# A change to a kernel

A Trainium2 kernel in Tile. Each change is traced through the code before it is run; then its result is given, and at the end why.

## The inputs

From the reference program:

~~~python
D_MODEL = 2048
BATCH = 1
SEQ = 256
DEPTH = 2
N_A_LAYERS = DEPTH // 2
N_B_LAYERS = DEPTH - N_A_LAYERS
CONV_WIDTH = 31
N_HEADS = 16
HEAD_DIM = D_MODEL // N_HEADS
D_FF = -(-(8 * D_MODEL) // (3 * 256)) * 256
BRANCHES = ((128, 1), (512, 4), (2048, 16))
BLOCK = 128
RMS_EPS = 1e-6
LN_EPS = 1e-5
kernel_name = "yoco_conformer_dilated_alibi"
_drawn_inputs = setup_inputs
def setup_inputs(seed: int = 0) -> dict:
    key = jax.random.key(seed)
    ks = jax.random.split(key, 24)
    D, F, W = D_MODEL, D_FF, CONV_WIDTH
    def dense(k, shape, fan_in):
        return jax.random.normal(k, shape, jnp.float32) * (fan_in ** -0.5)
    def gain(k, shape):
        return 1.0 + 0.02 * jax.random.normal(k, shape, jnp.float32)
    def bias(k, shape):
        return 0.02 * jax.random.normal(k, shape, jnp.float32)
    return {
        "x": jax.random.normal(ks[0], (BATCH, SEQ, D), jnp.float32),
        "a_norm_g": gain(ks[1], (N_A_LAYERS, D)),
        "conv_w1": dense(ks[2], (N_A_LAYERS, D, 2 * D), D),
        "conv_b1": bias(ks[3], (N_A_LAYERS, 2 * D)),
        "conv_dw": dense(ks[4], (N_A_LAYERS, W, D), W),
        "conv_dw_b": bias(ks[5], (N_A_LAYERS, D)),
        "conv_ln_g": gain(ks[6], (N_A_LAYERS, D)),
        "conv_ln_b": bias(ks[7], (N_A_LAYERS, D)),
        "conv_w2": dense(ks[8], (N_A_LAYERS, D, D), D),
        "conv_b2": bias(ks[9], (N_A_LAYERS, D)),
        "kv_norm_g": gain(ks[10], (D,)),
        "w_k": dense(ks[11], (D, D), D),
        "w_v": dense(ks[12], (D, D), D),
        "b_norm_g": gain(ks[13], (N_B_LAYERS, D)),
        "w_q": dense(ks[14], (N_B_LAYERS, D, D), D),
        "w_o": dense(ks[15], (N_B_LAYERS, D, D), D),
        "ffn_norm_g": gain(ks[16], (DEPTH, D)),
        "ffn_w_gate": dense(ks[17], (DEPTH, D, F), D),
        "ffn_w_up": dense(ks[18], (DEPTH, D, F), D),
        "ffn_w_down": dense(ks[19], (DEPTH, F, D), F),
        "final_norm_g": gain(ks[20], (D,)),
    }
def setup_inputs(seed=0):
    import zlib
    import numpy as np
    out = dict(_drawn_inputs(seed))
    spreads = {}
    factors = {'a_norm_g': 3.868,
     'conv_b1': 3.753,
     'conv_ln_g': 3.528,
     'conv_ln_b': 4.124,
     'kv_norm_g': 7.289,
     'b_norm_g': 8.0,
     'ffn_norm_g': 3.105,
     'final_norm_g': 2.864}
    for name, (base, spread) in spreads.items():
        noise = np.random.default_rng([zlib.crc32(name.encode()), seed]).standard_normal(out[name].shape)
        drawn = base * np.exp(spread * noise) if base else spread * noise
        out[name] = __import__('jax').numpy.asarray(drawn.astype(out[name].dtype))
    for name, factor in factors.items():
        out[name] = (out[name] * factor).astype(out[name].dtype)
    return out
~~~

## The kernel

This version passes the check below.

~~~python
from contextlib import ExitStack, nullcontext
import numpy as np
import concourse.bass as bass
import concourse.tile as tile
from concourse import mybir
from concourse._compat import with_exitstack
F32 = mybir.dt.float32
F32R = mybir.dt.float32r
AF = mybir.ActivationFunctionType
ALU = mybir.AluOpType
AX = mybir.AxisListType
PSUM = bass.MemoryType.PSUM
P = 128
D = 2048
S = 256
DT = D // P
F = 5632
FT = F // P
NH = 16
TAPS = 31
PAD = TAPS - 1
RMS_EPS = 1e-6
LN_EPS = 1e-5
SCALE = P ** -0.5
SLOPES = [2.0 ** (-8.0 * (h + 1) / NH) for h in range(NH)]
BRANCHES = ((128, 1), (512, 4), (2048, 16))
GK, NB = 4, 256
GKV, NBV = 2, 512
RAW, AHEAD = 4, 2
NATIVE = 4
TAPS_OF = [(6, 0)] * 14 + [(6, 0), (3, 16)]
_VEC = {}
_NV = 0
for _n, _w in (("a_g", DT), ("b1", 2 * DT), ("dw", DT * TAPS), ("dw_b", DT), ("ln_g", DT), ("ln_b", DT),
               ("b2", DT), ("kv_g", DT), ("b_g", DT), ("f0_g", DT), ("f1_g", DT), ("eps", 2)):
    _VEC[_n] = _NV
    _NV += _w
C_ONES, C_ID, C_DIST, C_CNT = 0, P, 2 * P, 5 * P
_NC = 8 * P
def _constants():
    c = np.zeros((P, _NC), np.float32)
    c[:, C_ONES:C_ONES + P] = 1.0 / D
    c[:, C_ID:C_ID + P] = np.eye(P, dtype=np.float32)
    p = np.arange(P)[:, None]
    k = np.arange(P)[None, :]
    for i, (qo, ko) in enumerate(((0, 0), (P, 0), (P, P))):
        dist = (p + qo) - (k + ko)
        cnt = np.zeros((P, P), np.float32)
        for window, dil in BRANCHES:
            cnt += (dist >= 0) & (dist % dil == 0) & (dist <= window)
        c[:, C_DIST + i * P:C_DIST + (i + 1) * P] = np.where(cnt > 0, dist, 1e30)
        c[:, C_CNT + i * P:C_CNT + (i + 1) * P] = cnt
    return c
FIRST, LINE = 16512, 512
def _up(n, k):
    return -(-n // k) * k
def _bc(ap, n):
    return ap.unsqueeze(1).broadcast_to([ap.shape[0], n, ap.shape[1]])
@with_exitstack
def trunk(ctx: ExitStack, tc: tile.TileContext, xT, vec, const, w1, w2, wk, wv, wq, wo, wg0, wu0, wd0, wg1, wu1, wd1, fing, out):
    nc = tc.nc
    fp = ctx.enter_context(tc.tile_pool(name="fp", bufs=1))
    vecs = fp.tile([P, _NV], F32, name="vecs")
    small = {n: [fp.tile([P, 8], F32, name=f"{n}{i}") for i in range(k)] for n, k in (("table", 2), ("rstdn", 1), ("den", 3), ("m", 2), ("ss", 2))}
    turn = dict.fromkeys(small, 0)
    used_b = _up(4 * _NV, 32) + 32 * sum(map(len, small.values()))
    fp.tile([P, (_up(FIRST + used_b, LINE) - FIRST - used_b) // 4], F32, name="fill")
    def little(name, n):
        i = turn[name]
        turn[name] = (i + 1) % len(small[name])
        return small[name][i][:, 0:n]
    cp = ctx.enter_context(tc.tile_pool(name="cp", bufs=1))
    rp = ctx.enter_context(tc.tile_pool(name="rp", bufs=1))
    wp = ctx.enter_context(tc.tile_pool(name="wp", bufs=1))
    sp = ctx.enter_context(tc.tile_pool(name="sp", bufs=2))
    cst = cp.tile([P, _NC], F32, name="cst")
    nc.scalar.dma_start(vecs[:, 0:3 * DT], vec[:, 0:3 * DT])
    ones = cst[:, C_ONES:C_ONES + P]
    ident = cst[:, C_ID:C_ID + P]
    rms_eps, ln_eps = (vecs[:, _VEC["eps"] + i:_VEC["eps"] + i + 1] for i in range(2))
    distm = cst[:, C_DIST:C_DIST + 3 * P]
    cnt = cst[:, C_CNT:C_CNT + 3 * P]
    def v(name, i, n=1):
        o = _VEC[name] + i
        return vecs[:, o:o + n]
    hT = rp.tile([P, DT, S], F32, name="hT")
    def new_x(pool, name, n=DT):
        return pool.tile([P, n, 2, S], F32R, name=name)
    blocks = []
    def plan(w, u, kt_n, gk=GK):
        blocks.extend((w, u, g, gk) for g in range(kt_n // gk))
    for u in range(DT):
        plan(w1, u, DT)
    for g in range(DT // GK):
        blocks.extend((w2, u, g, GK) for u in range(2))
    for u in range(2, DT // 2):
        plan(w2, u, DT)
    for wg, wu, wd in ((wg0, wu0, wd0), (wg1, wu1, wd1)):
        for u in range(FT // 2):
            plan(wg, u, DT)
            plan(wu, u, DT)
        if wd is wd1:
            for c in range(D // NBV):
                plan(wd, c, FT, GKV)
        else:
            for u in range(DT // 2):
                plan(wd, u, FT)
            for c in range(D // NBV):
                plan(wv, c, DT, GKV)
            for w in (wk, wq, wo):
                for u in range(DT // 2):
                    plan(w, u, DT)
    ready = []
    used = [0]
    conv_pool = []
    def emit_block():
        i = len(ready)
        w, u, g, gk = blocks[i]
        shape = [P, gk, GK * NB // gk]
        native = NATIVE if g == 0 and (w is w1 or w is w2 and u < 2) else 0
        if native:
            raw = conv_pool[0].tile(shape, F32, name="rawn", bufs=2)
        else:
            raw = wp.tile(shape, F32, name="raw", bufs=RAW)
        hi = lo = None
        if native < gk:
            hi = wp.tile(shape, F32R, name="whi", bufs=AHEAD + 1)
            lo = wp.tile(shape, F32R, name="wlo", bufs=AHEAD + 1)
        src = w[u, g].rearrange("p (k n) -> p k n", k=gk)
        step = gk if i >= DT // GK else 1 if i == 0 else 2
        for s in range(0, gk, step):
            if i < DT // GK:
                load_x(GK * g + s, step)
            part = slice(s, s + step)
            nc.sync.dma_start(raw[:, part, :], src[:, part, :])
            part = slice(max(s, native), s + step)
            if part.start < part.stop:
                nc.scalar.copy(hi[:, part, :], raw[:, part, :])
                eng = nc.gpsimd if (w is w1 and i >= 6) or (w is w2 and u < 2 and (u, g) in ((0, 1), (1, 1), (0, 2))) else nc.vector
                eng.tensor_tensor(out=lo[:, part, :], in0=raw[:, part, :], in1=hi[:, part, :].bitcast(F32), op=ALU.subtract)
        ready.append((raw, hi, lo))
        if i == DT // GK - 1:
            x_loaded()
    def next_block(w, u, g, ahead=AHEAD):
        i = used[0]
        used[0] += 1
        assert blocks[i][:3] == (w, u, g)
        while len(ready) < min(len(blocks), i + 1 + ahead):
            emit_block()
        return ready[i]
    queue = []
    def later(n, fn):
        queue.append([n, fn])
    def tick():
        for e in queue:
            e[0] -= 1
        for e in [e for e in queue if e[0] < 0]:
            queue.remove(e)
            e[1]()
    def flush():
        while queue:
            tick()
    one = ctx.enter_context(tc.tile_pool(name="one", bufs=1, space=PSUM))
    psum = []
    narrow_first = [False]
    def block(bk, x, hi, lo, tiles, kt_n):
        def wide():
            for kt, j, m, ws in tiles:
                nc.tensor.matmul(bk[:, m, :, :], hi[:, j, ws], x[:, kt, :, :], start=kt == 0, stop=kt == kt_n - 1 and m_last,
                                 skip_group_check=True)
        def narrow():
            for kt, j, m, ws in tiles:
                nc.tensor.matmul(bk[:, m, 0, :], lo[:, j, ws], x[:, kt, 0, :], start=False, stop=kt == kt_n - 1 and not m_last,
                                 skip_group_check=True)
        m_last = narrow_first[0] and tiles[0][0] > 0
        for fn in (narrow, wide) if m_last else (wide, narrow):
            fn()
        narrow_first[0] = not m_last
    def bank2():
        return psum[-1].tile([P, 2, 2, S], F32, name="pp", bufs=2)
    def aux(shape):
        return psum[-1].tile(shape, F32, name="aux", bufs=3 if len(psum) > 1 else 5)
    def project(w, u, kt_n, x, xf=None):
        bk = psum[-1].tile([P, 2, S], F32, name="pp", bufs=2) if xf is not None else bank2()
        for g in range(kt_n // GK):
            raw, hi, lo = next_block(w, u, g)
            tiles = [(g * GK + j, j, m, slice(m * P, (m + 1) * P)) for j in range(GK) for m in range(2)]
            if xf is not None:
                for kt, j, m, ws in tiles:
                    first, last = kt == 0, kt == kt_n - 1
                    if kt < NATIVE:
                        passes = ((raw, xf[:, j, :]),)
                    else:
                        passes = ((hi, x[:, kt, 0, :]), (hi, x[:, kt, 1, :]), (lo, x[:, kt, 0, :]))
                    for i, (a, b) in enumerate(passes):
                        nc.tensor.matmul(bk[:, m, :], a[:, j, ws], b, start=first and m == 0 and i == 0,
                                         stop=last and i == len(passes) - 1, skip_group_check=True)
            else:
                block(bk, x, hi, lo, tiles, kt_n)
            tick()
        return bk
    def project_pair(w, xf, x, bks):
        parts = [next_block(w, u, 0, 0)[0] for u in range(2)]
        for s in range(0, GK, 2):
            for bk, raw in zip(bks, parts):
                for kt in (s, s + 1):
                    for m in range(2):
                        nc.tensor.matmul(bk[:, m, 0, :], raw[:, kt, m * P:(m + 1) * P], xf[:, kt, :], start=kt == 0, stop=False,
                                         skip_group_check=True)
            yield
        for g in range(1, DT // GK):
            for u, bk in enumerate(bks):
                hi, lo = next_block(w, u, g, 0)[1:]
                tiles = [(g * GK + j, j, m, slice(m * P, (m + 1) * P)) for j in range(GK) for m in range(2)]
                for wide in ((True, False), (False, True))[u]:
                    for kt, j, m, ws in tiles:
                        if not wide:
                            nc.tensor.matmul(bk[:, m, 0, :], lo[:, j, ws], x[:, kt, 0, :], start=False, stop=False, skip_group_check=True)
                        else:
                            nc.tensor.matmul(bk[:, m, :, :], hi[:, j, ws], x[:, kt, :, :], start=False, stop=kt == DT - 1,
                                             skip_group_check=True)
                yield
    def project_nat(w, c, x, kt_n=DT, done=None):
        n = kt_n // GKV
        held = AHEAD + 1 if done else 0
        if done:
            outs = [aux([P, NBV]) for _ in range(2)]
        else:
            bk = bank2()
            outs = [bk[:, t, :, :].rearrange("p a b -> p (a b)") for t in range(2)]
        def tiles(hi, lo, g, j, t):
            kt = g * GKV + j
            o = outs[t]
            ts = slice(t * P, (t + 1) * P)
            nc.tensor.matmul(o, x[:, kt, 0, ts], hi[:, j, :], start=kt == 0, stop=False)
            nc.tensor.matmul(o, x[:, kt, 0, ts], lo[:, j, :], start=False, stop=False)
            nc.tensor.matmul(o, x[:, kt, 1, ts], hi[:, j, :], start=False, stop=kt == kt_n - 1)
        for g in range(n - held):
            hi, lo = next_block(w, c, g)[1:]
            for j in range(GKV):
                for t in range(2):
                    tiles(hi, lo, g, j, t)
            tick()
        last = []
        for t in range(2) if done else ():
            for g in range(n - held, n):
                if t == 0:
                    last.append(next_block(w, c, g)[1:])
                for j in range(GKV):
                    tiles(*last[g - n + held], g, j, t)
            done(t, outs[t])
        return outs
    def collect(bk, pool, name, bufs):
        t = pool.tile([P, 2, S], F32, name=name, bufs=bufs)
        nc.scalar.copy(t, bk[:, :, 1, :])
        nc.vector.tensor_tensor(out=t, in0=bk[:, :, 0, :], in1=t, op=ALU.add)
        return t
    def split_scaled(x, i, g):
        nc.scalar.activation(x[:, i, 0, :], hT[:, i, :], AF.Identity, scale=g)
        nc.vector.scalar_tensor_tensor(out=x[:, i, 1, :], in0=hT[:, i, :], scalar=g, in1=x[:, i, 0, :].bitcast(F32),
                                       op0=ALU.mult, op1=ALU.subtract)
    def table(func, ins):
        with tc.issue_after(ins):
            nc.scalar.activation(little("table", 1), ones[:, 0:1], func)
    class Norm:
        def __init__(self):
            self.acc = sp.tile([P, 2, S], F32, name="sqacc", bufs=2)
            self.n = 0
        def add(self, pair, square=nc.scalar, add=nc.gpsimd):
            sq = sp.tile([P, 2, S], F32, name="sq") if self.n else self.acc
            if square is nc.scalar:
                nc.scalar.activation(sq, pair, AF.Square)
            else:
                square.tensor_tensor(out=sq, in0=pair, in1=pair, op=ALU.mult)
            if self.n:
                add.tensor_tensor(out=self.acc, in0=self.acc, in1=sq, op=ALU.add)
            self.n += 1
        def rstd(self):
            st = aux([P, S])
            for i in range(2):
                nc.tensor.matmul(st, ones, self.acc[:, i, :], start=i == 0, stop=i == 1)
            r = sp.tile([P, S], F32, name="rstd")
            nc.scalar.activation(r, st, AF.Sqrt, bias=rms_eps)
            nc.vector.reciprocal(r, r)
            self.r = r
        def rstd_nat(self):
            st = aux([P, 2])
            for t in range(2):
                for i in range(2):
                    nc.tensor.matmul(st[:, t:t + 1], self.acc[:, i, t * P:(t + 1) * P], ones[:, 0:1], start=i == 0, stop=i == 1)
            r = little("rstdn", 2)
            nc.scalar.activation(r, st, AF.Sqrt, bias=rms_eps)
            nc.vector.reciprocal(r, r)
            self.rn = r
    def residual(bk, u, bias, norm):
        h2 = hT[:, 2 * u:2 * u + 2, :]
        if bias is None:
            nc.vector.tensor_tensor(out=h2, in0=bk[:, :, 0, :], in1=h2, op=ALU.add)
        else:
            for i in range(2):
                nc.vector.scalar_tensor_tensor(out=h2[:, i, :], in0=bk[:, i, 0, :], scalar=v(bias, 2 * u + i), in1=h2[:, i, :],
                                               op0=ALU.add, op1=ALU.add)
        nc.vector.tensor_tensor(out=h2, in0=bk[:, :, 1, :], in1=h2, op=ALU.add)
        norm.add(h2)
    def out_proj(w, kt_n, x, bias, g, first=()):
        nx = new_x(rp, "x")
        norm = Norm()
        for u in range(DT // 2):
            residual(first[u] if u < len(first) else project(w, u, kt_n, x), u, bias, norm)
            for i in (2 * u, 2 * u + 1):
                split_scaled(nx, i, v(g, i))
        return nx, norm
    x = new_x(rp, "x")
    norm = Norm()
    with tc.tile_pool(name="cv", bufs=1) as cv, tc.tile_pool(name="cvu", bufs=1) as cvu:
        conv_psum = ExitStack()
        psum.append(conv_psum.enter_context(tc.tile_pool(name="psc", bufs=1, space=PSUM)))
        conv_pool.append(cv)
        cT = cv.tile([P, DT, S], F32, name="cT")
        xf = cv.tile([P, NATIVE, S], F32, name="xf")
        diag = cv.tile([P, TAPS_OF[-1][1], P], F32, name="diag", tag="z")
        up = cvu.tile([P, DT, PAD + S], F32, name="up")
        nc.gpsimd.memset(up[:, :, 0:PAD], 0.0)
        warm = little("table", 1)
        nc.scalar.activation(warm, up[:, 0, 0:1], AF.Identity)
        def load_x(kt, n):
            nc.sync.dma_start(hT[:, kt:kt + n, :], xT[:, kt:kt + n, :])
            for j in range(kt, kt + n):
                if j < NATIVE:
                    nc.vector.tensor_scalar(out=xf[:, j, :], in0=hT[:, j, :], scalar1=v("a_g", j), scalar2=None, op0=ALU.mult)
                else:
                    split_scaled(x, j, v("a_g", j))
        def x_loaded():
            nc.sync.dma_start(cst, const)
            nc.sync.dma_start(vecs[:, 3 * DT:], vec[:, 3 * DT:])
            for j in range(0, DT, 2):
                norm.add(hT[:, j:j + 2, :], *((nc.gpsimd, nc.gpsimd) if j < DT // 2 else (nc.scalar, nc.vector)))
        shift = None
        def glu(bk, j):
            nc.vector.tensor_tensor(out=bk, in0=bk, in1=_bc(norm.r, 2), op=ALU.mult)
            gate = cv.tile([P, S], F32, name="gate", bufs=2)
            sigmoid = nc.scalar.activation(gate, bk[:, 0, :], AF.Sigmoid, bias=v("b1", DT + j))
            nc.vector.scalar_tensor_tensor(out=up[:, j, PAD:], in0=bk[:, 1, :], scalar=v("b1", j), in1=gate, op0=ALU.add, op1=ALU.mult)
            return sigmoid.ins
        n_diag = TAPS_OF[-1][1]
        def set_diag(k):
            nc.scalar.activation(diag[:, k, :], ident, AF.Copy, scale=v("dw", (DT - 1) * TAPS + k))
        def conv(j):
            n_pool, n_pe = TAPS_OF[j]
            n_vec = TAPS - n_pool - n_pe
            acc = [aux([P, S]) for _ in range(3 if n_pe else 2)]
            parts = []
            leaves = 0
            def tap(k):
                return up[:, j, k:k + S], v("dw", j * TAPS + k)
            def on_pe():
                for k in range(n_pe):
                    nc.tensor.matmul(acc[2], diag[:, k, :], tap(k)[0], start=k == 0, stop=k == n_pe - 1)
            def on_vector(k, i):
                win, w = tap(k)
                if i < 2:
                    nc.scalar.activation(acc[i], win, AF.Copy, scale=w)
                else:
                    nc.vector.scalar_tensor_tensor(out=acc[i % 2], in0=win, scalar=w, in1=acc[i % 2], op0=ALU.mult, op1=ALU.add)
            def products(lo, hi):
                for k in range(lo, hi):
                    if k % 4 == 0:
                        parts.append(cv.tile([P, 4, S], F32, name="prod", bufs=3))
                    dst = parts[-1][:, k % 4, :]
                    if k == n_pool:
                        nc.scalar.activation(dst, shift, AF.Copy, scale=-1.0)
                    else:
                        win, w = tap(TAPS - n_pool + k)
                        if k == 0:
                            i = nc.scalar.activation(dst, win, AF.Identity, scale=w, bias=v("dw_b", j))
                        else:
                            i = nc.scalar.activation(dst, win, AF.Copy, scale=w)
                        last_product[:] = [i.ins]
            def step(n):
                if n == 0:
                    nonlocal leaves
                    leaves = n_pool + (shift is not None)
                if n == 0 and n_pe:
                    on_pe()
                vector = [i for i in range(n_vec) if i * 4 // n_vec == n]
                if n_pe:
                    for i in vector:
                        on_vector(n_pe + i, i)
                if n < 2:
                    products(*((0, 4) if n == 0 else (4, leaves)))
                if not n_pe:
                    for i in vector:
                        on_vector(n_pe + i, i)
                a = parts[0]
                if n == 2:
                    for q in range(4, leaves, 4):
                        m = min(4, leaves - q)
                        nc.gpsimd.tensor_tensor(out=a[:, 0:m, :], in0=a[:, 0:m, :], in1=parts[q // 4][:, 0:m, :], op=ALU.add)
                    for m in (2, 1):
                        nc.gpsimd.tensor_tensor(out=a[:, 0:m, :], in0=a[:, 0:m, :], in1=a[:, m:2 * m, :], op=ALU.add)
                if n == 3:
                    for i, b in enumerate(acc):
                        nc.vector.tensor_tensor(out=cT[:, j, :], in0=b, in1=cT[:, j, :] if i else a[:, 0, :], op=ALU.add)
            return step
        def set_shift():
            nonlocal shift
            st = aux([P, S])
            nc.tensor.matmul(st, ones, cT[:, 0, :], start=True, stop=True)
            shift = cv.tile([P, S], F32, name="shift")
            nc.scalar.activation(shift, st, AF.Copy, scale=float(DT))
        last_product = []
        st = one.tile([P, 2, S], F32, name="st", tag="one")
        left = []
        sqa = []
        def stats(j):
            if j in (0, DT - 3, DT - 2, DT - 1):
                sq = cv.tile([P, S], F32, name=f"sq{j}", bufs=1)
                nc.scalar.activation(sq, cT[:, j, :], AF.Square)
                if j == 0:
                    sqa.append(sq)
            else:
                sq = cv.tile([P, S], F32, name="sq", bufs=2)
                nc.scalar.activation(sq, cT[:, j, :], AF.Square)
                nc.gpsimd.tensor_tensor(out=sqa[0], in0=sqa[0], in1=sq, op=ALU.add)
            nc.tensor.matmul(st[:, 0, :], ones, cT[:, j, :], start=j == 0, stop=j == DT - 1, skip_group_check=True)
            if j == DT - 3:
                nc.tensor.matmul(st[:, 1, :], ones, sqa[0], start=False, stop=False, skip_group_check=True)
            if j >= DT - 3:
                nc.tensor.matmul(st[:, 1, :], ones, sq, start=False, stop=j == DT - 1, skip_group_check=True)
        for j in range(DT):
            bk = project(w1, j, DT, x, xf)
            if j == 0:
                norm.rstd()
                later(6, set_shift)
                later(8, lambda: nc.gpsimd.tensor_tensor(out=cT[:, 0:2, :], in0=cT[:, 0:2, :], in1=_bc(shift, 2), op=ALU.subtract))
            with tc.high_priority():
                sigmoid = glu(bk, j)
            step = conv(j)
            for n in range(4):
                later(n, lambda step=step, n=n: step(n))
            if 4 <= j < 13:
                with tc.issue_after(sigmoid):
                    for k in range((j - 4) * n_diag // 9, (j - 3) * n_diag // 9):
                        set_diag(k)
            if j < DT - 3:
                later(12, lambda j=j: stats(j))
            else:
                left.append(j)
        flush()
        table(AF.Sqrt, last_product[-1])
        for _ in range(3):
            emit_block()
        for j in left:
            stats(j)
        conv_psum.close()
        psum.append(ctx.enter_context(tc.tile_pool(name="ps", bufs=1, space=PSUM)))
        z = cv.tile([P, DT, 2, S], F32R, name="z", tag="z")
        bks = [bank2(), bank2()]
        pair = project_pair(w2, cT, z, bks)
        with tc.manual_schedule(engines={mybir.EngineType.Activation, mybir.EngineType.DVE, mybir.EngineType.Pool}):
            mu = cv.tile([P, S], F32, name="mu")
            rl = sp.tile([P, S], F32, name="rstd")
            groups = [(0, 1), (1, 1)] + [(j, 2) for j in range(2, DT, 2)]
            def centred(j, n, eng, m):
                c2 = cT[:, j:j + n, :]
                eng.tensor_tensor(out=c2, in0=c2, in1=_bc(m, n), op=ALU.subtract)
            def scaled(j, n):
                c2 = cT[:, j:j + n, :]
                nc.vector.tensor_tensor(out=c2, in0=c2, in1=_bc(st[:, 1, :], n), op=ALU.mult)
                for q in range(j, j + n):
                    nc.scalar.activation(cT[:, q, :], cT[:, q, :], AF.Silu, bias=v("ln_b", q), scale=v("ln_g", q))
            def parted(j, n):
                nc.vector.tensor_copy(z[:, j:j + n, 0, :], cT[:, j:j + n, :])
                nc.vector.tensor_tensor(out=z[:, j:j + n, 1, :], in0=cT[:, j:j + n, :], in1=z[:, j:j + n, 0, :].bitcast(F32), op=ALU.subtract)
            nc.scalar.activation(rl, st[:, 0, :], AF.Square)
            nc.scalar.copy(mu, st[:, 0, :])
            centred(*groups[0], nc.vector, st[:, 0, :])
            nc.vector.tensor_tensor(out=rl, in0=st[:, 1, :], in1=rl, op=ALU.subtract)
            nc.scalar.activation(rl, rl, AF.Sqrt, bias=ln_eps)
            centred(*groups[1], nc.vector, st[:, 0, :])
            for j, n in groups[5:]:
                centred(j, n, nc.gpsimd, mu)
            nc.vector.reciprocal(st[:, 1, :], rl)
            for i, (j, n) in enumerate(groups):
                if 2 <= i < 5:
                    centred(j, n, nc.vector, st[:, 0, :])
                scaled(j, n)
                if j in (1, 2):
                    next(pair)
                if j >= 8:
                    parted(j - 4, 2)
                if j == 10:
                    next(pair)
                    next(pair)
            emit_block()
            parted(12, 2)
            next(pair)
            parted(14, 2)
            next(pair)
            emit_block()
            emit_block()
            next(pair)
            next(pair)
            parted(0, 2)
            parted(2, 2)
        x, norm = out_proj(w2, DT, z, "b2", "f0_g", bks)
    silu = []
    def ffn_hidden(ff, wg, wu, x, norm):
        hid = new_x(ff, "hid", FT)
        for u in range(FT // 2):
            if u == 0:
                later(1, norm.rstd)
            bg = project(wg, u, DT, x)
            t = collect(bg, ff, "t", 4)
            nc.gpsimd.tensor_tensor(out=t, in0=t, in1=_bc(norm.r, 2), op=ALU.mult)
            silu.append(nc.scalar.activation(t, t, AF.Silu).ins)
            nc.gpsimd.tensor_tensor(out=t, in0=t, in1=_bc(norm.r, 2), op=ALU.mult)
            o = collect(project(wu, u, DT, x), ff, "t", 4)
            nc.vector.tensor_tensor(out=o, in0=o, in1=t, op=ALU.mult)
            nc.scalar.copy(hid[:, 2 * u:2 * u + 2, 0, :], o)
            nc.gpsimd.tensor_tensor(out=hid[:, 2 * u:2 * u + 2, 1, :], in0=o, in1=hid[:, 2 * u:2 * u + 2, 0, :].bitcast(F32),
                                    op=ALU.subtract)
        return hid
    with tc.tile_pool(name="ff", bufs=1) as ff:
        x, norm = out_proj(wd0, FT, ffn_hidden(ff, wg0, wu0, x, norm), None, "kv_g")
    with tc.tile_pool(name="at", bufs=1) as ap:
        vn = ap.tile([P, 2, D], F32, name="vn")
        kT = ap.tile([P, DT, S], F32, name="kT")
        o = new_x(ap, "o")
        def head(h, q):
            e = ap.tile([P, 3 * P], F32, name="e", bufs=3)
            den = little("den", 2)
            pT = ap.tile([P, 3, P], F32, name="pT", bufs=2)
            halves = ((0, slice(0, P)), (1, slice(P, 3 * P)))
            def weights():
                sc = aux([P, 3 * P])
                nc.tensor.matmul(sc[:, 0:P], q[:, 0:P], kT[:, h, 0:P], start=True, stop=True)
                nc.tensor.matmul(sc[:, P:3 * P], q[:, P:S], kT[:, h, :], start=True, stop=True)
                nc.vector.scalar_tensor_tensor(out=e, in0=distm, scalar=-SLOPES[h] / SCALE, in1=sc, op0=ALU.mult, op1=ALU.add)
                m = little("m", 2)
                for t, sl in halves:
                    nc.vector.tensor_reduce(out=m[:, t:t + 1], in_=e[:, sl], axis=AX.X, op=ALU.max)
                nc.vector.tensor_scalar(out=m, in0=m, scalar1=-SCALE, scalar2=None, op0=ALU.mult)
                for t, sl in halves:
                    nc.scalar.activation(e[:, sl], e[:, sl], AF.Exp, bias=m[:, t:t + 1], scale=SCALE)
                for t, sl in halves:
                    nc.vector.scalar_tensor_tensor(out=e[:, sl], in0=e[:, sl], scalar=1.0, in1=cnt[:, sl], op0=ALU.mult,
                                                   op1=ALU.mult, accum_out=den[:, t:t + 1])
                nc.vector.reciprocal(den, den)
                for t, sl in halves:
                    nc.scalar.activation(e[:, sl], e[:, sl], AF.Identity, scale=den[:, t:t + 1])
            def transpose():
                pt = one.tile([P, 3, P], F32, name="pt", tag="one")
                for a in range(3):
                    nc.tensor.transpose(pt[:, a, :], e[:, a * P:(a + 1) * P], ident)
                nc.scalar.copy(pT, pt)
            def values():
                po = aux([P, S])
                nc.tensor.matmul(po, vn[:, 0, h * P:(h + 1) * P], pT[:, 0:2, :], start=True, stop=False)
                nc.tensor.matmul(po[:, P:S], vn[:, 1, h * P:(h + 1) * P], pT[:, 2, :], start=False, stop=True)
                nc.scalar.copy(o[:, h, 0, :], po)
                nc.vector.tensor_tensor(out=o[:, h, 1, :], in0=po, in1=o[:, h, 0, :].bitcast(F32), op=ALU.subtract)
            for n, fn in zip((1, 3, 4) if h < NH - 2 else (0, 1, 2), (weights, transpose, values)):
                later(n, fn)
        later(1, norm.rstd)
        later(1, norm.rstd_nat)
        for c in range(D // NBV):
            bk = project_nat(wv, c, x)
            for t in range(2):
                nc.scalar.activation(vn[:, t, c * NBV:(c + 1) * NBV], bk[t], AF.Identity,
                                     scale=norm.rn[:, t:t + 1])
        for u in range(DT // 2):
            if u == DT // 2 - 1:
                for j in range(DT):
                    later(j // GK, lambda j=j: split_scaled(x, j, v("b_g", j)))
            t = collect(project(wk, u, DT, x), ap, "t", 3)
            nc.gpsimd.tensor_tensor(out=kT[:, 2 * u:2 * u + 2, :], in0=t, in1=_bc(norm.r, 2), op=ALU.mult)
        for u in range(DT // 2):
            qT = collect(project(wq, u, DT, x), ap, "t", 3)
            nc.vector.tensor_tensor(out=qT, in0=qT, in1=_bc(norm.r, 2), op=ALU.mult)
            for i in range(2):
                head(2 * u + i, qT[:, i, :])
        x, norm = out_proj(wo, DT, o, None, "f1_g")
    with tc.tile_pool(name="ff", bufs=1) as ff:
        hid = ffn_hidden(ff, wg1, wu1, x, norm)
        table(AF.Sqrt, silu[-1])
        both = new_x(rp, "x").bitcast(F32).rearrange("p t a s -> p (t a s)").rearrange("p (i t n) -> p i t n", i=2, t=2)
        hn, on = both[:, 0, :, :], both[:, 1, :, :]
        ss = [little("ss", 8) for t in range(2)]
        gain = []
        for c in range(D // NBV):
            gain.append(ff.tile([P, 2, S], F32, name="t", bufs=4).rearrange("p a b -> p (a b)"))
            nc.scalar.dma_start(gain[c], fing[:, c * NBV:(c + 1) * NBV])
        def turn_over(i, t):
            pt = aux([P, 4, P])
            for a in range(4):
                nc.tensor.transpose(pt[:, a, :], hT[:, 4 * i + a, t * P:(t + 1) * P], ident)
            nc.scalar.copy(hn[:, t, 4 * i * P:4 * (i + 1) * P], pt.rearrange("p a b -> p (a b)"))
        for i in range(DT // 4):
            for t in range(2):
                later(2 * i + t, lambda i=i, t=t: turn_over(i, t))
        def add(c, t, p):
            cs = slice(c * NBV, (c + 1) * NBV)
            nc.vector.tensor_tensor(out=hn[:, t, cs], in0=p, in1=hn[:, t, cs], op=ALU.add)
            nc.vector.scalar_tensor_tensor(out=on[:, t, cs], in0=hn[:, t, cs], scalar=1.0, in1=hn[:, t, cs], op0=ALU.mult, op1=ALU.mult,
                                           accum_out=ss[t][:, c:c + 1])
            if c < D // NBV - 1:
                nc.gpsimd.tensor_tensor(out=on[:, t, cs], in0=hn[:, t, cs], in1=gain[c], op=ALU.mult)
        for c in range(D // NBV - 1):
            bk = project_nat(wd1, c, hid, FT)
            for t in range(2):
                add(c, t, bk[t])
        for t in range(2):
            r = ss[t][:, 4:5]
            nc.vector.tensor_reduce(out=r, in_=ss[t][:, 0:3], axis=AX.X, op=ALU.add)
            nc.vector.tensor_scalar(out=r, in0=r, scalar1=1.0 / D, scalar2=RMS_EPS, op0=ALU.mult, op1=ALU.add)
        def done(t, p):
            c = D // NBV - 1
            add(c, t, p)
            r = ss[t][:, 5:6]
            nc.scalar.activation(r, ss[t][:, c:c + 1], AF.Sqrt, scale=1.0 / D, bias=ss[t][:, 4:5])
            nc.vector.reciprocal(r, r)
            for i, eng in ((0, nc.scalar), (2, nc.vector), (1, nc.scalar), (3, nc.vector)):
                cs = slice(i * NBV, (i + 1) * NBV)
                if i == c:
                    nc.vector.scalar_tensor_tensor(out=on[:, t, cs], in0=hn[:, t, cs], scalar=r, in1=gain[c], op0=ALU.mult, op1=ALU.mult)
                elif eng is nc.scalar:
                    nc.scalar.activation(on[:, t, cs], on[:, t, cs], AF.Identity, scale=r)
                else:
                    nc.vector.tensor_scalar(out=on[:, t, cs], in0=on[:, t, cs], scalar1=r, scalar2=None, op0=ALU.mult)
                (nc.scalar if eng is nc.scalar else nc.sync).dma_start(out[t, :, cs], on[:, t, cs])
        project_nat(wd1, D // NBV - 1, hid, FT, done)
def _rows(a):
    return np.ascontiguousarray(a.reshape(-1, P).T)
def _blocks(w, gk=GK, nb=NB):
    k, n = w.shape
    b = w.reshape(k // (gk * P), gk, P, n // nb, nb).transpose(3, 0, 2, 1, 4)
    return np.ascontiguousarray(b).reshape(n // nb, k // (gk * P), P, gk * nb)
def _layout(x, a_norm_g, conv_w1, conv_b1, conv_dw, conv_dw_b, conv_ln_g, conv_ln_b, conv_w2, conv_b2, kv_norm_g,
            w_k, w_v, b_norm_g, w_q, w_o, ffn_norm_g, ffn_w_gate, ffn_w_up, ffn_w_down, final_norm_g):
    dw = conv_dw[0].reshape(TAPS, DT, P).transpose(2, 1, 0).reshape(P, DT * TAPS)
    parts = [_rows(a_norm_g[0]), _rows(conv_b1[0]), dw, _rows(conv_dw_b[0]), _rows(conv_ln_g[0]), _rows(conv_ln_b[0]),
             _rows(conv_b2[0]), _rows(kv_norm_g), _rows(b_norm_g[0]), _rows(ffn_norm_g[0]), _rows(ffn_norm_g[1]),
             np.broadcast_to(np.float32([RMS_EPS, LN_EPS]), (P, 2))]
    w1 = conv_w1[0].reshape(D, 2, DT, P)[:, ::-1].transpose(0, 2, 1, 3).reshape(D, 2 * D)
    return {
        "xT": np.ascontiguousarray(x[0].T.reshape(DT, P, S).transpose(1, 0, 2)),
        "vec": np.ascontiguousarray(np.concatenate(parts, axis=1)),
        "const": _constants(),
        "w1": _blocks(w1), "w2": _blocks(conv_w2[0]), "wk": _blocks(w_k), "wv": _blocks(w_v, GKV, NBV), "wq": _blocks(w_q[0]),
        "wo": _blocks(w_o[0]),
        "wg0": _blocks(ffn_w_gate[0]), "wu0": _blocks(ffn_w_up[0]), "wd0": _blocks(ffn_w_down[0]),
        "wg1": _blocks(ffn_w_gate[1]), "wu1": _blocks(ffn_w_up[1]), "wd1": _blocks(ffn_w_down[1], GKV, NBV),
        "fing": np.ascontiguousarray(np.broadcast_to(final_norm_g, (P, D))),
    }
def kernel(**inputs):
    import concourse.bacc as bacc
    from concourse.bass_utils import run_bass_kernel_spmd
    arrays = _layout(**{n: np.asarray(a) for n, a in inputs.items()})
    nc = bacc.Bacc("TRN2", target_bir_lowering=False, num_devices=1)
    args = [nc.dram_tensor(n, a.shape, mybir.dt.from_np(a.dtype), kind="ExternalInput").ap() for n, a in arrays.items()]
    o = nc.dram_tensor("out", (2, P, D), F32, kind="ExternalOutput").ap()
    with tile.TileContext(nc) as tc:
        trunk(tc, *args, o)
    r = run_bass_kernel_spmd(nc, [arrays], core_ids=[0])
    got = r.results[0]["out"]
    return np.ascontiguousarray(got).reshape(1, S, D)
~~~

## The check

Each version is built for the chip and then run in the instruction-level simulator with its race detector on. The run must end, and the outputs must be finite and agree with the reference within bounds. A version can fail by a data race, a semaphore race, a deadlock, NaN or inf, wrong values, a read of memory that it has not written, or a refusal by the build. The simulator fills memory that was never written with NaN and refuses most reads of bytes that still belong to an earlier tile. Tile gives a tile its slot at its first write; tiles of one tag take their slots in the order in which the code first writes them, while other ready work may be reordered; a deadlock over slots is found when the kernel is built.

## Change 1, to the kernel above

~~~diff
--- before.py
+++ after.py
@@ -28,7 +28,7 @@
 GKV, NBV = 2, 512
 RAW, AHEAD = 4, 2
 NATIVE = 4
-TAPS_OF = [(6, 0)] * 14 + [(6, 0), (3, 16)]
+TAPS_OF = [(6, 0)] * 14 + [(6, 10), (3, 16)]
 _VEC = {}
 _NV = 0
 for _n, _w in (("a_g", DT), ("b1", 2 * DT), ("dw", DT * TAPS), ("dw_b", DT), ("ln_g", DT), ("ln_b", DT),
@@ -89,7 +89,9 @@
     blocks = []
     def plan(w, u, kt_n, gk=GK):
         blocks.extend((w, u, g, gk) for g in range(kt_n // gk))
-    for u in range(DT):
+    for g in range(DT // GK):
+        blocks.extend((w1, u, g, GK) for u in range(2))
+    for u in range(2, DT):
         plan(w1, u, DT)
     for g in range(DT // GK):
         blocks.extend((w2, u, g, GK) for u in range(2))
@@ -127,19 +129,20 @@
             hi = wp.tile(shape, F32R, name="whi", bufs=AHEAD + 1)
             lo = wp.tile(shape, F32R, name="wlo", bufs=AHEAD + 1)
         src = w[u, g].rearrange("p (k n) -> p k n", k=gk)
-        step = gk if i >= DT // GK else 1 if i == 0 else 2
+        with_x = w is w1 and u == 0
+        step = gk if not with_x else 1 if g == 0 else 2
         for s in range(0, gk, step):
-            if i < DT // GK:
+            if with_x:
                 load_x(GK * g + s, step)
             part = slice(s, s + step)
             nc.sync.dma_start(raw[:, part, :], src[:, part, :])
             part = slice(max(s, native), s + step)
             if part.start < part.stop:
                 nc.scalar.copy(hi[:, part, :], raw[:, part, :])
-                eng = nc.gpsimd if (w is w1 and i >= 6) or (w is w2 and u < 2 and (u, g) in ((0, 1), (1, 1), (0, 2))) else nc.vector
+                eng = nc.gpsimd if (w is w1 and u > 1) or (w is w2 and u < 2 and (u, g) in ((0, 1), (1, 1), (0, 2))) else nc.vector
                 eng.tensor_tensor(out=lo[:, part, :], in0=raw[:, part, :], in1=hi[:, part, :].bitcast(F32), op=ALU.subtract)
         ready.append((raw, hi, lo))
-        if i == DT // GK - 1:
+        if with_x and g == DT // GK - 1:
             x_loaded()
     def next_block(w, u, g, ahead=AHEAD):
         i = used[0]
@@ -180,25 +183,30 @@
         return psum[-1].tile([P, 2, 2, S], F32, name="pp", bufs=2)
     def aux(shape):
         return psum[-1].tile(shape, F32, name="aux", bufs=3 if len(psum) > 1 else 5)
-    def project(w, u, kt_n, x, xf=None):
-        bk = psum[-1].tile([P, 2, S], F32, name="pp", bufs=2) if xf is not None else bank2()
+    def project(w, u, kt_n, x):
+        bk = bank2()
         for g in range(kt_n // GK):
-            raw, hi, lo = next_block(w, u, g)
-            tiles = [(g * GK + j, j, m, slice(m * P, (m + 1) * P)) for j in range(GK) for m in range(2)]
-            if xf is not None:
-                for kt, j, m, ws in tiles:
-                    first, last = kt == 0, kt == kt_n - 1
-                    if kt < NATIVE:
-                        passes = ((raw, xf[:, j, :]),)
-                    else:
-                        passes = ((hi, x[:, kt, 0, :]), (hi, x[:, kt, 1, :]), (lo, x[:, kt, 0, :]))
-                    for i, (a, b) in enumerate(passes):
-                        nc.tensor.matmul(bk[:, m, :], a[:, j, ws], b, start=first and m == 0 and i == 0,
-                                         stop=last and i == len(passes) - 1, skip_group_check=True)
-            else:
-                block(bk, x, hi, lo, tiles, kt_n)
+            hi, lo = next_block(w, u, g)[1:]
+            block(bk, x, hi, lo, [(g * GK + j, j, m, slice(m * P, (m + 1) * P)) for j in range(GK) for m in range(2)], kt_n)
             tick()
         return bk
+    def project_mixed(w, units, x, xf):
+        bks = [aux([P, 2, S]) if i else psum[-1].tile([P, 2, S], F32, name="pp", bufs=2) for i in range(len(units))]
+        for g in range(DT // GK):
+            for u, bk in zip(units, bks):
+                raw, hi, lo = next_block(w, u, g)
+                for j in range(GK):
+                    kt = g * GK + j
+                    for m in range(2):
+                        if kt < NATIVE:
+                            passes = ((raw, xf[:, j, :]),)
+                        else:
+                            passes = ((hi, x[:, kt, 0, :]), (hi, x[:, kt, 1, :]), (lo, x[:, kt, 0, :]))
+                        for i, (a, b) in enumerate(passes):
+                            nc.tensor.matmul(bk[:, m, :], a[:, j, m * P:(m + 1) * P], b, start=kt == 0 and m == 0 and i == 0,
+                                             stop=kt == DT - 1 and i == len(passes) - 1, skip_group_check=True)
+                tick()
+        return bks
     def project_pair(w, xf, x, bks):
         parts = [next_block(w, u, 0, 0)[0] for u in range(2)]
         for s in range(0, GK, 2):
@@ -318,7 +326,7 @@
         conv_pool.append(cv)
         cT = cv.tile([P, DT, S], F32, name="cT")
         xf = cv.tile([P, NATIVE, S], F32, name="xf")
-        diag = cv.tile([P, TAPS_OF[-1][1], P], F32, name="diag", tag="z")
+        diag = cv.tile([P, sum(n for _, n in TAPS_OF), P], F32, name="diag", tag="z")
         up = cvu.tile([P, DT, PAD + S], F32, name="up")
         nc.gpsimd.memset(up[:, :, 0:PAD], 0.0)
         warm = little("table", 1)
@@ -334,7 +342,7 @@
             nc.sync.dma_start(cst, const)
             nc.sync.dma_start(vecs[:, 3 * DT:], vec[:, 3 * DT:])
             for j in range(0, DT, 2):
-                norm.add(hT[:, j:j + 2, :], *((nc.gpsimd, nc.gpsimd) if j < DT // 2 else (nc.scalar, nc.vector)))
+                norm.add(hT[:, j:j + 2, :], *((nc.gpsimd, nc.gpsimd) if j < 4 else (nc.scalar, nc.vector)))
         shift = None
         def glu(bk, j):
             nc.vector.tensor_tensor(out=bk, in0=bk, in1=_bc(norm.r, 2), op=ALU.mult)
@@ -342,23 +350,27 @@
             sigmoid = nc.scalar.activation(gate, bk[:, 0, :], AF.Sigmoid, bias=v("b1", DT + j))
             nc.vector.scalar_tensor_tensor(out=up[:, j, PAD:], in0=bk[:, 1, :], scalar=v("b1", j), in1=gate, op0=ALU.add, op1=ALU.mult)
             return sigmoid.ins
-        n_diag = TAPS_OF[-1][1]
-        def set_diag(k):
-            nc.scalar.activation(diag[:, k, :], ident, AF.Copy, scale=v("dw", (DT - 1) * TAPS + k))
+        on_diag = [(j, k) for j in range(DT) for k in range(TAPS_OF[j][1])]
+        n_diag = len(on_diag)
+        def set_diag(i):
+            j, k = on_diag[i]
+            nc.scalar.activation(diag[:, i, :], ident, AF.Copy, scale=v("dw", j * TAPS + k))
         def conv(j):
             n_pool, n_pe = TAPS_OF[j]
             n_vec = TAPS - n_pool - n_pe
-            acc = [aux([P, S]) for _ in range(3 if n_pe else 2)]
+            acc = [aux([P, S]) for _ in range(3 if j == DT - 1 else 2)]
+            pe_acc = acc[-1]
+            begun = n_pe > 0 and j < DT - 1
             parts = []
             leaves = 0
             def tap(k):
                 return up[:, j, k:k + S], v("dw", j * TAPS + k)
             def on_pe():
                 for k in range(n_pe):
-                    nc.tensor.matmul(acc[2], diag[:, k, :], tap(k)[0], start=k == 0, stop=k == n_pe - 1)
+                    nc.tensor.matmul(pe_acc, diag[:, on_diag.index((j, k)), :], tap(k)[0], start=k == 0, stop=k == n_pe - 1)
             def on_vector(k, i):
                 win, w = tap(k)
-                if i < 2:
+                if i < 2 and not (i and begun):
                     nc.scalar.activation(acc[i], win, AF.Copy, scale=w)
                 else:
                     nc.vector.scalar_tensor_tensor(out=acc[i % 2], in0=win, scalar=w, in1=acc[i % 2], op0=ALU.mult, op1=ALU.add)
@@ -383,12 +395,12 @@
                 if n == 0 and n_pe:
                     on_pe()
                 vector = [i for i in range(n_vec) if i * 4 // n_vec == n]
-                if n_pe:
+                if j == DT - 1:
                     for i in vector:
                         on_vector(n_pe + i, i)
                 if n < 2:
                     products(*((0, 4) if n == 0 else (4, leaves)))
-                if not n_pe:
+                if j < DT - 1:
                     for i in vector:
                         on_vector(n_pe + i, i)
                 a = parts[0]
@@ -428,11 +440,13 @@
             if j >= DT - 3:
                 nc.tensor.matmul(st[:, 1, :], ones, sq, start=False, stop=j == DT - 1, skip_group_check=True)
         for j in range(DT):
-            bk = project(w1, j, DT, x, xf)
+            if j == 0:
+                first = project_mixed(w1, (0, 1), x, xf)
+            bk = first[j] if j < 2 else project_mixed(w1, (j,), x, xf)[0]
             if j == 0:
                 norm.rstd()
                 later(6, set_shift)
-                later(8, lambda: nc.gpsimd.tensor_tensor(out=cT[:, 0:2, :], in0=cT[:, 0:2, :], in1=_bc(shift, 2), op=ALU.subtract))
+                later(8, lambda: nc.gpsimd.tensor_tensor(out=cT[:, 0:3, :], in0=cT[:, 0:3, :], in1=_bc(shift, 3), op=ALU.subtract))
             with tc.high_priority():
                 sigmoid = glu(bk, j)
             step = conv(j)
~~~

### Trace

1. Hunks in order.
- `TAPS_OF`: channel tile 14 becomes (6, 10).
- `plan`: w1 units 0 and 1 are interleaved by g.
- `emit_block`: `with_x` picks when `load_x` and `x_loaded` run; the engine test becomes `u > 1`.
- `project` loses `xf`; `project_mixed` takes one "pp" bank and, for a second unit, an "aux" bank.
- `diag` (tag "z") grows to 26 matrices.
- `x_loaded`: squares from j=4 on go to ScalarE and VectorE.
- `set_diag` and `conv`: `on_diag` indices, `pe_acc`, `begun`.
- Main loop: units 0 and 1 are projected together; the shift is subtracted from `cT[:, 0:3, :]`.

2. Block order. `blocks` starts (u0,g0), (u1,g0), (u0,g1), (u1,g1), …, (u0,g3), (u1,g3), indices 0 to 7, then u=2 at 8 to 11, up to u=15 at 60 to 63. `project_mixed(w1, (0, 1), …)` loops g outside and u inside, the same order, so the assert in `next_block` holds; single units ask g=0..3 in turn. After index 63 `ready` is 66 long, and three more `emit_block()` calls are made before the pair with `ahead` 0. The w2 order is untouched.

3. Are `xf` and `x` written before they are read? Block 0 loads kt 0..3 by ones, block 2 kt 4..7, block 4 kt 8..11, block 6 kt 12..15, the last three by twos. The first reader of kt 4 is (u0,g1), index 2, which `next_block(0)` has already emitted. `load_x` uses only `v("a_g", j)`, columns 0..15 of the 48 loaded at the top. Block 6 is emitted at index 4 and triggers `x_loaded`, which loads `cst` and the other vectors. Their first readers are `norm.rstd()` and the convolution, later in the code. Closed.

4. Weight slots. Blocks 0 and 1 are native: both take "rawn" (bufs=2), with `hi = lo = None`, and only `raw` is used since kt < 4. Block 8 reuses a slot after the g=0 matmuls. "whi" and "wlo" have three slots: blocks 2, 3, 4 fill them at index 2; block 5 is emitted inside `next_block` for index 3, after block 2's matmuls were written. No wait on later work arises.

5. PSUM. "pp" has two banks, "aux" five, "st" one: eight. `[P, 2, S]` fp32 is 2 × 256 × 4 = 2048 B, one bank, so the aux use fits. Could interleaving break accumulation? The two units have separate banks. Within each, `start=kt == 0 and m == 0 and i == 0` clears that bank's bits once; the m=1 columns are then overwritten at their first matmul and added to after. This matches the PSUM page of the Trainium skill: a `first_mm` clears the bits of one whole bank over the quadrants written.

6. Slots of "aux" at the start. First writes in order: unit 1's bank, `rstd`'s `st`, conv(0)'s two, conv(1)'s two. The sixth waits for one of the first two. `st` is freed by the Sqrt; unit 1's bank by `glu(first[1], 1)`, which needs only `norm.r` and its own matmuls. Neither depends on conv(1)'s accumulators. The "pp" bank for u=3 waits for `glu` of u=0, likewise free of them. Closed.

7. Ticks. The eight ticks of the first call meet an empty queue. Counting from then, u=2's projection makes ticks 1..4, u=3's ticks 5..8. Now conv(0) and conv(1) are both queued before tick 1 and run step n together at tick n+1. "prod" has three slots.
- Tick 1: conv(0) takes A0 and conv(1) B0.
- Tick 2: conv(0) takes A1, then conv(1) wants B1, a fourth tile.
- Is this a deadlock? A1 is freed by conv(0)'s step 2 on GpSimd, written at tick 3, after B1's first write.
- That step reads only A0 and A1, whose ScalarE products precede B1. On GpSimd, conv(1)'s step 2 comes after conv(0)'s.
- Nothing freeing A1 depends on B1, and other ready work may be scheduled while B1 waits for its slot. No cycle; B1 then takes A1's slot.

8. The shift. `later(6, set_shift)` fires at tick 7; `cT[:, 0, :]` was written at tick 4, so its source is ready. Which channels lack the extra leaf? `leaves` is set in step 0: conv(0), conv(1) at tick 1 and conv(2) at tick 5 see `shift is None`; conv(3) at tick 9 sees it set. conv(2) writes `cT[:, 2, :]` at tick 8; the subtract of `0:3` fires at tick 9. Exactly tiles 0, 1, 2 are shifted there. Stats of 0 and 1 fire at tick 13, in that order, and of 2 at tick 17, all after the subtraction. `start=j == 0` still comes first on `st`.

9. Diagonals. `on_diag` lists (14, 0..9) then (15, 0..15), 26 entries. The ranges `(j - 4) * n_diag // 9` to `(j - 3) * n_diag // 9` run 0..2 at j=4 and end at 26 for j=12, covering all without a gap. The tile holds 26 × 512 = 13312 B against 32768 B for `z` of the same tag, so the slot does not grow. `set_diag` uses `v("dw", j * TAPS + k)`, the right tile's taps. All are written before step 0 of conv(14).

10. conv(14). n_vec = 31 − 6 − 10 = 15. PE takes taps 0..9, `on_vector(n_pe + i, i)` taps 10..24, products taps 25..30: 31 in all. `acc` has two tiles and `pe_acc = acc[1]`. Step 0 runs the ten matmuls first, with start at k=0 and stop at k=9. Then i=0 writes `acc[0]` by a ScalarE Copy, while i=1 has `begun` true and so adds into `acc[1]` on VectorE; an overwrite there would have lost the PE taps. VectorE reads one PSUM tensor and one from SBUF, and Tile orders it behind the matmuls. Step 3 sums both accumulators and `a`.

11. conv(15): three accumulators, `pe_acc = acc[2]`, `begun` false, so i=0 and i=1 both initialise by Copy. Its 12 vector taps start at 16 and three products finish at 30. conv(14) and conv(15) together need five aux banks, which is the pool.

12. Norm. Pair j=0 writes `acc` on GpSimd, j=2 adds there, j≥4 squares on ScalarE and adds on VectorE; all operands are SBUF and the chain through `acc` is a dependency Tile tracks. `rstd` follows all eight pairs. `lo` for w1 blocks below u=2 is made on VectorE from SBUF, which is legal.

13. Weighing. No wrong index, missing write or cyclic wait was found. The riskiest new access is conv(1)'s second "prod" tile under three slots, closed by conv(0)'s `parts[q // 4]` read, which needs nothing from conv(1). Next is the shift bookkeeping, closed by `cT[:, 0:3, :]` at tick 9 after conv(2)'s tick 8. The forecast is a pass, with remaining doubt on the slot scheduling.

Verdict before the run: it passes the check (chance of passing: 86 in 100).

### Result

The version passed the check.

## Why change 1 passed

A near version read memory that it had not written, or went out of bounds:

~~~text
RuntimeError: Attempt to read data for psum tensor aux_401 (id: 6) accessed memory that's uninitialized
~~~

From that version to this one:

~~~diff
--- before.py
+++ after.py
@@ -401,5 +401,5 @@
                 if n < 2:
                     products(*((0, 4) if n == 0 else (4, leaves)))
-                else:
+                if j < DT - 1:
                     for i in vector:
                         on_vector(n_pe + i, i)
~~~

The easiest place to break was the guard on the second vector loop in `step`. `on_vector` starts an accumulator with a ScalarE Copy only for i = 0 and, unless `begun`, i = 1; every later tap reads `acc[i % 2]` as `in1`. Those first taps must therefore run before the others.

For tiles 0 to 13 there are 25 vector taps, and `i * 4 // n_vec == n` puts i = 0..6 in step 0, 7..12 in step 1, 13..18 in step 2 and 19..24 in step 3. `if j < DT - 1:` stands on its own, so all four steps run their share and step 0 writes both banks. Tile 15 takes the earlier `if j == DT - 1:` loop once.

In the near version an `else:` belonged to `if n < 2:`. Tiles 0 to 14 then skipped their taps in steps 0 and 1, the Copies included, and began at step 2; for a 25-tap tile that is i = 13, an add into `acc[1]`. That fits the message, which names a PSUM tensor `aux_401` read uninitialized; the reader is likely this add. The same `else:` would also repeat tile 15's vector taps i = 6 to 11, which are taps 22 to 27 (not run past the error).

The deciding rule, that unwritten PSUM may as a rule not be read, comes from the message and the stated check.

On a chip. No chip run of this version is shown, and a pass in the simulator leaves that open.

The trace in hindsight. The forecast was right. The recounted figures hold: blocks 60 to 63 for the last w1 unit, eight PSUM banks, 26 diagonals in 13312 B, the subtraction of the shift at tick 9 after conv(2) ends at tick 8, and 15 vector taps for tile 14.

Step 10 came closest to the deciding place, but for tile 14 alone: it puts the Copy of `acc[0]` in step 0 without quoting `if j < DT - 1:`. No step splits the 25 taps of tiles 0 to 13 over the four steps, so the near version's fault was not separately excluded. The result settles the doubt on slot scheduling that step 13 left open: the build found no deadlock over the "prod" slots of step 7.

To carry over. When a change rewrites the branch that selects which stage issues accumulation taps, list the taps of each stage for every kind of channel, and check that the tap that overwrites the accumulator is issued before any tap that reads it.
